# A change to a kernel

A Trainium2 kernel in Tile. Each change is traced through the code before it is run; then its result is given, and at the end why.

## The inputs

From the reference program:

~~~python
D_MODEL = 1024
BATCH = 1
SEQ = 1024
DEPTH = 2
CHUNK = 64
QBLOCK = 64
N_EVEN = (DEPTH + 1) // 2
N_ODD = DEPTH // 2
A_HEADS = 8
A_HEAD_DIM = 64
A_WIDTH = A_HEADS * A_HEAD_DIM
IDX_HEADS = 16
IDX_DIM = 64
TOPK_MAX = 256
REL_BUCKETS = 32
REL_MAX_DIST = 128
B_GROUPS = 8
B_GROUP_DIM = 64
B_WIDTH = B_GROUPS * B_GROUP_DIM
B_CHUNK = 128
C_HEADS = 8
C_KEY_DIM = 128
C_VAL_DIM = 128
C_WIDTH = C_HEADS * C_VAL_DIM
D_FF = 2816
CONV_WIDTH = 3
EPS = 1e-6
AB_SPLITS = (A_WIDTH, A_WIDTH, A_WIDTH, IDX_HEADS * IDX_DIM, IDX_DIM, IDX_HEADS, B_WIDTH, B_WIDTH)
AB_IN = sum(AB_SPLITS)
C_SPLITS = (C_HEADS * C_KEY_DIM, C_HEADS * C_KEY_DIM, C_WIDTH, C_WIDTH)
C_IN = sum(C_SPLITS)
kernel_name = 'hybrid_dsa_gmlp_hgrn2_convffn'
F32 = jnp.float32
_drawn_inputs = setup_inputs
def setup_inputs(seed: int = 0) -> dict:
    key = jax.random.key(seed)
    ks = jax.random.split(key, 19)
    def nrm(k, shape, scale):
        return jax.random.normal(k, shape, F32) * scale
    def gain(k, shape):
        return 1.0 + 0.05 * jax.random.normal(k, shape, F32)
    return {
        'x': nrm(ks[0], (BATCH, SEQ, D_MODEL), 1.0),
        'rel_bias': nrm(ks[1], (REL_BUCKETS, A_HEADS), 0.5),
        'hgrn_lb': nrm(ks[2], (DEPTH, C_HEADS * C_KEY_DIM), 0.5),
        'mix_norm': gain(ks[3], (DEPTH, D_MODEL)),
        'ffn_norm': gain(ks[4], (DEPTH, D_MODEL)),
        'final_norm': gain(ks[5], (D_MODEL,)),
        'ab_w_in': nrm(ks[6], (N_EVEN, D_MODEL, AB_IN), D_MODEL ** -0.5),
        'ab_idx_k_norm': gain(ks[7], (N_EVEN, IDX_DIM)),
        'ab_gmlp_norm': gain(ks[8], (N_EVEN, B_WIDTH)),
        'ab_w_s': nrm(ks[9], (N_EVEN, B_GROUPS, B_CHUNK, B_CHUNK), B_CHUNK ** -0.5),
        'ab_b_s': 1.0 + nrm(ks[10], (N_EVEN, B_GROUPS, B_CHUNK), 0.02),
        'ab_w_out': nrm(ks[11], (N_EVEN, A_WIDTH + B_WIDTH, D_MODEL), (A_WIDTH + B_WIDTH) ** -0.5),
        'c_w_in': nrm(ks[12], (N_ODD, D_MODEL, C_IN), D_MODEL ** -0.5),
        'c_out_norm': gain(ks[13], (N_ODD, C_VAL_DIM)),
        'c_w_out': nrm(ks[14], (N_ODD, C_WIDTH, D_MODEL), C_WIDTH ** -0.5),
        'ffn_w_up': nrm(ks[15], (DEPTH, D_MODEL, 2 * D_FF), D_MODEL ** -0.5),
        'ffn_conv_w': nrm(ks[16], (DEPTH, CONV_WIDTH, 2 * D_FF), CONV_WIDTH ** -0.5),
        'ffn_conv_b': nrm(ks[17], (DEPTH, 2 * D_FF), 0.02),
        'ffn_w_down': nrm(ks[18], (DEPTH, D_FF, D_MODEL), D_FF ** -0.5),
    }
def setup_inputs(seed=0):
    import zlib
    import numpy as np
    out = dict(_drawn_inputs(seed))
    spreads = {}
    factors = {'ab_idx_k_norm': 200.0,
     'ab_gmlp_norm': 9.03,
     'ab_b_s': 19.579,
     'ffn_conv_b': 3.02,
     'rel_bias': 4.486,
     'hgrn_lb': 6.244,
     'ffn_norm': 2.921,
     'c_out_norm': 19.363}
    for name, (base, spread) in spreads.items():
        noise = np.random.default_rng([zlib.crc32(name.encode()), seed]).standard_normal(out[name].shape)
        drawn = base * np.exp(spread * noise) if base else spread * noise
        out[name] = __import__('jax').numpy.asarray(drawn.astype(out[name].dtype))
    for name, factor in factors.items():
        out[name] = (out[name] * factor).astype(out[name].dtype)
    return out
~~~

## The kernel

This version passes the check below. Parts that the changes do not touch are left out, as marked.

~~~python
from contextlib import ExitStack
import numpy as np
import concourse.bass as bass
import concourse.tile as tile
from concourse import bass_utils, mybir
from concourse._compat import with_exitstack
FT = mybir.dt.float32
FR = mybir.dt.float32r
BF = mybir.dt.bfloat16
I32 = mybir.dt.int32
AF = mybir.ActivationFunctionType
OP = mybir.AluOpType
PSUM = bass.MemoryType.PSUM
DRAM = bass.MemoryType.DRAM
P = 128
T = 1024
H = 512
D = 1024
KT = D // P
# ... lines 20 to 25 left out
C_Q, C_K, C_V, C_IQ, C_IK, C_U, C_G = 0, 512, 1024, 1536, 2560, 2640, 3152
# ... lines 27 to 31 left out
def trunk(ctx, tc, a, out):
    nc = tc.nc
    act, dve, pool, pe = nc.scalar, nc.vector, nc.gpsimd, nc.tensor
    def pool_(name, bufs, **kw):
        return tc.tile_pool(name=name, bufs=bufs, reuse_waits="tile", **kw)
    const = ctx.enter_context(tc.tile_pool(name="const", bufs=1, reuse_waits="tile"))
    wpool = ctx.enter_context(tc.tile_pool(name="wpool", bufs=1, reuse_waits="tile"))
    dram = ctx.enter_context(tc.tile_pool(name="dram", bufs=1, space=DRAM))
    mm_ps = ctx.enter_context(tc.tile_pool(name="mm_ps", bufs=2, space=PSUM, reuse_waits="tile"))
    ident = const.tile([P, P], FT, name="ident")
    nc.sync.dma_start(ident, a["c_ident"])
    ones = const.tile([P, P], FT, name="ones")
    dve.memset(ones, 1.0)
    ones_r = const.tile([P, P], FR, name="ones_r")
    dve.tensor_copy(ones_r, ones)
    mhalf = const.tile([P, 8], FT, name="mhalf")
    dve.memset(mhalf, -0.5)
    def bank():
        return mm_ps.tile([P, H], FT, name="bank")
    def pbank():
        return mm_ps.tile([P, H], FT, name="pbank")
    def f(ap):
        return ap.bitcast(FT)
    def weights(src, place, m=1024, on_pool=True):
        raw = wpool.tile([P, 1024], FT, name="raw", bufs=2)[:, 0:m]
        nc.sync.dma_start(place(raw), src)
        hi = wpool.tile([P, 1024], FR, name="whi", bufs=4)[:, 0:m]
        lo = wpool.tile([P, 1024], FR, name="wlo", bufs=4)[:, 0:m]
# ... lines 60 to 65 left out
    def w_cols(w, c0, n=P, on_pool=True):
        src = w.rearrange("(k p) c -> p k c", p=P)[:, :, c0:c0 + n]
        hi, lo = weights(src, lambda r: r.rearrange("p (k c) -> p k c", c=n), KT * n, on_pool)
        return hi.rearrange("p (k c) -> p k c", k=KT), lo.rearrange("p (k c) -> p k c", k=KT)
    def w_wide(w, c0):
        src = w.rearrange("(k p) c -> p k c", p=P)
        r = []
        for h in range(2):
            hi, lo = weights(src[:, 4 * h:4 * h + 4, c0:c0 + 256], lambda t: t.rearrange("p (k c) -> p k c", c=256))
            hv, lv = hi.rearrange("p (k c) -> p k c", c=256), lo.rearrange("p (k c) -> p k c", c=256)
            r += [(hv[:, k], lv[:, k]) for k in range(4)]
        return r
# ... lines 78 to 89 left out
    def columns(rows, name, dma=nc.scalar):
        n = sum(r.shape[0] for r in rows)
        st = const.tile([P, P], FT, name="cst")
        at = 0
# ... lines 94 to 96 left out
        pt = bank()
        pe.transpose(pt[:, 0:n], st[0:n, :], ident[0:n, 0:n])
        c = const.tile([P, n], FT, name="col_" + name)
# ... lines 100 to 102 left out
    xd = [dram.tile([P, T], FT, name=f"xd{k}") for k in range(KT)]
# ... lines 104 to 106 left out
    def tables():
        with tc.tile_pool(name="lbp", bufs=1, reuse_waits="tile") as lp:
# ... lines 109 to 116 left out
            dve.tensor_tensor(out=sm, in0=p0[:, 0:1], in1=p0[:, 1:2], op=OP.add)
            dve.reciprocal(sm, sm)
            dve.tensor_tensor(out=p0, in0=p0, in1=sm.to_broadcast([8, 2, P]), op=OP.mult)
            dve.tensor_tensor(out=lbo[:, 0:1], in0=p0[:, 0:1], in1=p0[:, 1:2], op=OP.add)
            dve.tensor_tensor(out=lbo[:, 0:1], in0=lbo[:, 0:1], in1=p0[:, 0:1], op=OP.subtract)
            dve.tensor_scalar(out=lbo[:, 1:2], in0=lbo[:, 0:1], scalar1=-1.0, scalar2=1.0, op0=OP.mult, op1=OP.add)
            for r in range(2):
                nc.sync.dma_start(lbd[r].rearrange("(k p) -> k p", p=P), lbo[:, r])
        with tc.tile_pool(name="tb", bufs=1) as tb:
# ... lines 126 to 130 left out
            for c in range(3):
                o = bank()
# ... lines 133 to 136 left out
    def pow_rstd(r, s, scale, eng=dve):
        n = r.shape[-1]
        eng.tensor_scalar(out=r, in0=s, scalar1=scale, scalar2=EPS, op0=OP.mult, op1=OP.add)
        pool.tensor_tensor(out=r, in0=r, in1=mhalf[:, 0:n], op=OP.pow)
    def rstd(acc, scale, npool):
        s = bank()
        for i in range(4):
            pe.matmul(s[:, i * P:(i + 1) * P], acc[:, i * P:(i + 1) * P], ones, start=True, stop=True)
        r = npool.tile([P, 4], FT, name="r4")
        pow_rstd(r, s.rearrange("p (i c) -> p i c", c=P)[:, :, 0], scale)
        return r
    def on_all(r, npool):
        rh, rl = (npool.tile([P, 4], FR, name=n) for n in ("r4h", "r4l"))
        dve.tensor_copy(rh, r)
        dve.tensor_tensor(out=rl, in0=r, in1=f(rh), op=OP.subtract)
        o = bank()
        for n, v in enumerate((rh, rl)):
            dg = npool.tile([P, H], FR, name=f"dg{n}", bufs=1)
            dve.tensor_tensor(out=dg.rearrange("p (i c) -> p i c", c=P), in0=ident.unsqueeze(1).to_broadcast([P, 4, P]),
# ... lines 156 to 178 stand in the diff
        return (big.tile([P, KT, H], FR, name=f"bhi{hf}"), big.tile([P, KT, H], FR, name=f"blo{hf}"))
    def fm(o, wt, src, cols):
        for k in range(KT):
            mm3(o, (wt[0][:, k], wt[1][:, k]), (src[0][:, k, cols], src[1][:, k, cols]), k == 0, k == KT - 1)
    def tmaj(o, wt, src, i):
        h_ = src[i // 4]
        c = slice(i % 4 * P, i % 4 * P + P)
        for k in range(KT):
            mm3(o, (h_[0][:, k, c], h_[1][:, k, c]), wt[k], k == 0, k == KT - 1)
    mix0 = ctx.enter_context(ExitStack())
    h = [pair(0), pair(1)]
    with pool_("xp", 1) as xp:
        mcol = columns([a["mix_norm"].rearrange("l (k p) -> (l k) p", p=P)], "m", nc.sync)
        g_mix = (mcol[:, 0:8], mcol[:, 8:16])
        xin = []
        for i in range(8):
            xin.append(xp.tile([P, D], FT, name="xin", bufs=8))
            (nc.sync, nc.scalar)[i % 2].dma_start(xin[i], a["x"][0, i * P:(i + 1) * P, :])
        for hf in range(2):
            dg = []
            for i in range(4):
                t = xp.tile([P, D], FT, name="xs", bufs=2)
                ss = xp.tile([P, 1], FT, name="ss", bufs=4)
                act.activation(t, xin[4 * hf + i], AF.Square, accum_out=ss)
                pow_rstd(ss, ss, 1.0 / D)
                dg.append(xp.tile([P, P], FT, name="dg", bufs=8))
                dve.tensor_scalar(out=dg[i], in0=ident, scalar1=ss, scalar2=None, op0=OP.mult)
            for k in range(KT):
                pt = bank()
                for i in range(4):
                    pe.matmul(pt[:, i * P:(i + 1) * P], xin[4 * hf + i][:, k * P:(k + 1) * P], dg[i], start=True, stop=True)
                g = g_mix[0][:, k:k + 1]
# ... lines 211 to 213 left out
        for hf in range(2):
            for k in range(KT):
# ... lines 216 to 223 left out
    g_ffn, g_fin = (gcol[:, 0:8], gcol[:, 8:16]), gcol[:, 16:24]
# ... lines 225 to 232 left out
    acc = [None, None] + [tri(P * (i + 1)) for i in range(2, 8)]
# ... lines 234 to 238 left out
    with tc.tile_pool(name="idx", bufs=1, reuse_waits="tile") as ip, tc.tile_pool(name="idx2", bufs=2, reuse_waits="tile") as ip2:
# ... lines 240 to 242 left out
        wt = w_cols(w_ab, C_IK, 80, on_pool=False)
        ikw = ip.tile([80, T], FT, name="ikw")
        for hf in range(2):
            o = pbank()
            fm(o[0:80, :], wt, h[hf], slice(0, H))
            act.activation(ikw[:, halves[hf]], o[0:80, :], AF.Copy)
        tm = ip.tile([P, 8, 80], FT, name="tm")
        for g in range(2):
            o = bank()
# ... lines 252 to 257 left out
        sq = ip.tile([P, 8, 64], FT, name="sq")
        dve.tensor_tensor(out=sq, in0=tm[:, :, 0:64], in1=tm[:, :, 0:64], op=OP.mult)
        ss = ip.tile([P, 8], FT, name="ss")
        dve.tensor_reduce(out=ss, in_=sq, axis=mybir.AxisListType.X, op=OP.add)
        pow_rstd(ss, ss, 1.0 / 64)
# ... lines 263 to 266 left out
        ka = ip.tile([P, T], FR, name="ka")
        kb = ip.tile([P, T], FR, name="kb")
        for g in range(2):
            o = bank()
            for i in range(4):
                pe.transpose(o[:, i * P:(i + 1) * P], ik2[:, 4 * g + i].rearrange("p s d -> p (s d)"), ident)
            for s, (h_, l_) in enumerate(((ka, kb), (kb, ka))):
                r = slice(64 * s, 64 * s + 64)
# ... lines 275 to 277 left out
        for m in range(8):
# ... lines 279 to 282 left out
            wt = w_cols(w_ab, C_IQ + m * P)
            qs = [ip2.tile([P, 768], FR, name=f"iq{e}") for e in range(2)]
            for hf, n in ((0, 256), (1, 512)):
                o = pbank()
                fm(o[:, 0:n], wt, h[hf], slice(H - n, H))
                c = slice(0, 256) if hf == 0 else slice(256, 768)
                for e in range(2):
                    r, z = slice(64 * e, 64 * e + 64), slice(64 - 64 * e, 128 - 64 * e)
                    act.activation(qs[e][r, c], o[r, 0:n], AF.Copy)
                    dve.tensor_tensor(out=qs[e][z, c], in0=o[r, 0:n], in1=f(qs[e][r, c]), op=OP.subtract)
            for i in range(2, 8):
                n = P * (i + 1)
                for e in range(2):
# ... lines 296 to 303 left out
                    if hd == 0:
                        dve.tensor_scalar(out=acc[i], in0=rl[:, 0:n], scalar1=iw[:, i, 0:1], scalar2=None, op0=OP.mult)
                    else:
                        dve.scalar_tensor_tensor(out=acc[i], in0=rl[:, 0:n], scalar=iw[:, i, hd:hd + 1], in1=acc[i],
                                                 op0=OP.mult, op1=OP.add)
        for i in range(2, 8):
            dve.memset(acc[i][0:64, i * P + 64:(i + 1) * P], NEG)
    vp = mix0.enter_context(tc.tile_pool(name="vp", bufs=1, reuse_waits="tile"))
    qd = [dram.tile([P, T], FT, name=f"qd{m}") for m in range(4)]
    kd = [dram.tile([P, T], FT, name=f"kd{m}") for m in range(4)]
    op0 = mix0.enter_context(pool_("op0", 1))
    def operands(hd, op, raws):
        m, e = hd // 2, hd % 2
        src_q, src_k = qd[m][64 * e:64 * e + 64, :], kd[m][64 * e:64 * e + 64, :]
        hi_ = slice(64, 128)
        sq, ka = (op.tile([P, T], FR, name=f"{n}{e}") for n in ("sq", "ska"))
        kb = op.tile([P, T], FR, name=f"skb{e}")
# ... lines 321 to 323 left out
        act.activation(sq, qq, AF.Copy, scale=-0.125)
        dve.scalar_tensor_tensor(out=sq[hi_], in0=qq[hi_], scalar=-0.125, in1=f(sq[hi_]), op0=OP.mult,
# ... lines 326 to 331 left out
        return sq, ka, kb
    def bias_of(hd, op):
        bias = op.tile([P, T], FT, name=f"bias{hd % 2}")
        nc.sync.dma_start(bias, bass.AP(ts_d[hd].tensor, ts_d[hd].offset + 127, [[1152, P], [1, T]]))
        return bias
    with pool_("gm2", 2) as gp2, pool_("gm", 1) as gp, pool_("bis", 2) as bp, pool_("up", 1) as up_:
# ... lines 338 to 342 left out
        for g in range(2):
            ws = gp2.tile([P, 4, P], FT, name="ws", bufs=1)
            nc.scalar.dma_start(ws, a["ab_w_s"][0, 4 * g:4 * g + 4].rearrange("g i j -> i g j"))
            o = bank()
# ... lines 347 to 353 left out
        for dst, c0 in ((vg, C_G), (u, C_U)):
            for c in range(2):
                wt = w_wide(w_ab, c0 + 256 * c)
                for hf in range(2):
                    o = twobank().rearrange("p (i n) -> p i n", n=256)
                    for i in range(4):
                        tmaj(o[:, i], wt, h, 4 * hf + i)
                    for i in (0, 2):
# ... lines 362 to 364 left out
                        act.activation(t, o[:, i:i + 2], AF.Square, scale=GELU_A)
                        act.activation(t, t, AF.Identity, bias=ones[:, 0:1])
                        pool.tensor_tensor(out=t, in0=t, in1=z, op=OP.mult)
                        act.activation(t, t, AF.Tanh, scale=GELU_B)
                        act.activation(t, t, AF.Identity, bias=ones[:, 0:1])
                        pool.tensor_tensor(out=z, in0=t, in1=z, op=OP.mult)
            if dst is vg:
                for i in range(8):
                    t = gp2.tile([P, 512], FT, name="gs", bufs=1)
                    act.activation(t, vg[:, i], AF.Square, accum_out=ss[:, i:i + 1])
                pow_rstd(ss, ss, 0.25 / 512, pool)
# ... lines 376 to 379 left out
        def spatial(g):
            o = bank()
            ov = o.rearrange("p (n c) -> p n c", c=64)
            pe.matmul(ov, wst[:, g], vg[:, :, 64 * g:64 * g + 64], start=True, stop=True)
            t = gp2.tile([P, 8, 64], FT, name="gs", bufs=1)
            act.activation(t, ov, AF.Identity, bias=bs[:, g:g + 1])
            pool.tensor_tensor(out=u[:, :, 64 * g:64 * g + 64], in0=t, in1=u[:, :, 64 * g:64 * g + 64], op=OP.mult)
        for m in range(4):
            for c0, dd in ((C_Q, qd), (C_K, kd)):
                wt = w_cols(w_ab, c0 + m * P)
                t = gp2.tile([P, T], FT, name="qk")
                o = twobank()
                for hf in range(2):
                    fm(o[:, halves[hf]], wt, h[hf], slice(0, H))
                act.activation(t, o, AF.Copy)
                nc.sync.dma_start(dd[m], t)
                spatial(2 * m + (dd is kd))
        v_t = vp.tile([P, 8, 512], FT, name="v_t")
        for c in range(2):
            wt = w_wide(w_ab, C_V + 256 * c)
            for hf in range(2):
                o = twobank().rearrange("p (i n) -> p i n", n=256)
                for i in range(4):
                    tmaj(o[:, i], wt, h, 4 * hf + i)
                act.activation(v_t[:, 4 * hf:4 * hf + 4, 256 * c:256 * c + 256], o, AF.Copy)
        ops = operands(0, op0, lambda: gp2.tile([P, T], FT, name="qk"))
# ... lines 406 to 410 left out
        def count(i, cand):
# ... lines 412 to 414 left out
            dve.tensor_scalar(out=junk[:, 0:n], in0=acc[i], scalar1=cand, scalar2=None, op0=OP.is_ge, op1=OP.add,
# ... lines 416 to 436 left out
        for i in range(2, 8):
# ... lines 438 to 440 left out
            r = gp2.tile([P, T], FT, name="qk")
            need = bp.tile([P, 1], FT, name="need")
            dve.tensor_scalar(out=g[:, 0:n], in0=acc[i], scalar1=t_, scalar2=None, op0=OP.is_gt, op1=OP.add, accum_out=need)
            dve.tensor_scalar(out=need, in0=need, scalar1=-1.0, scalar2=float(TOPK), op0=OP.mult, op1=OP.add)
            dve.tensor_scalar(out=e[:, 0:n], in0=acc[i], scalar1=t_, scalar2=None, op0=OP.is_equal)
            dve.tensor_tensor_scan(out=r[:, 0:n], data0=ones[:, 0:1].to_broadcast([P, n]), data1=e[:, 0:n], initial=0.0, op0=OP.mult, op1=OP.add)
            dve.scalar_tensor_tensor(out=e[:, 0:n], in0=r[:, 0:n], scalar=need, in1=e[:, 0:n], op0=OP.is_le, op1=OP.mult)
            dve.scalar_tensor_tensor(out=mask[i], in0=g[:, 0:n], scalar=-1.0, in1=e[:, 0:n], op0=OP.add, op1=OP.add)
# ... lines 449 to 452 left out
        for hf in range(2):
            for c in range(4):
                o = pbank() if c % 2 else bank()
# ... lines 456 to 458 left out
    with tc.tile_pool(name="at", bufs=1, reuse_waits="tile") as ap1, tc.tile_pool(name="at2", bufs=2, reuse_waits="tile") as ap2:
# ... lines 460 to 462 left out
        def line():
            turn[0] += 1
            return f(wpool.tile([P, T], FR, name="whi" if turn[0] % 2 else "wlo", bufs=4))
        def probabilities(sq, ka, kb, bias, i):
            n = P * (i + 1)
            s = twobank()
            for c0, cn in chunks(n):
                q_ = sq[:, i * P:i * P + P]
# ... lines 471 to 477 left out
            dve.tensor_tensor_reduce(out=l[:, 0:n], in0=s[:, 0:n], in1=bias[:, 896 - i * P:896 - i * P + n],
                                     scale=1.0, scalar=-NEG, op0=OP.add, op1=OP.min, accum_out=mn)
# ... lines 480 to 484 left out
        def transposed(hd, i, l):
            n = P * (i + 1)
            all_, pts = None if hd % 2 else tri(n), []
            for g in range(0, i + 1, 4):
                o = bank()
# ... lines 490 to 495 left out
                pts.append(pt)
            return pts
        def values(m, i, pts, o):
            ts = slice(i % 4 * P, i % 4 * P + P)
# ... lines 500 to 507 left out
        with tc.manual_schedule(engines={mybir.EngineType.PE}):
            for t in range(len(steps) + 3):
                if t < len(steps):
# ... lines 511 to 515 left out
                    if ii[0] == 0 and hd < 7:
                        ops = operands(hd + 1, ap1 if hd % 2 == 0 else op0,
                                       lambda: wpool.tile([P, T], FT, name="raw", bufs=2)) + (bias_of(hd + 1, ap1),)
                if 2 <= t < len(steps) + 2:
                    hd, ii = steps[t - 2]
                    for i in ii:
                        pts[hd, i] = transposed(hd, i, ls.pop((hd, i)))
                if t >= 3 and steps[t - 3][0] % 2:
                    hd, ii = steps[t - 3]
                    for i in ii:
                        if i % 4 == 0:
                            yo = pbank()
                        values(hd // 2, i, (pts.pop((hd - 1, i)), pts.pop((hd, i))), yo)
# ... lines 529 to 531 left out
    def out_proj(hf, w, y, place, rp, stored=False, between=None):
        for m in range(KT):
            if between and m in between:
                between[m]()
            wt = w_cols(w, m * P)
            xo = rp.tile([P, H], FT, name="xo", bufs=2)
            nc.scalar.dma_start(xo, xd[m][:, halves[hf]])
            o = pbank()
            fm(o, wt, y[hf], slice(0, H))
            dve.tensor_tensor(out=xo if stored else place(m), in0=o, in1=xo, op=OP.add)
            if stored:
                nc.sync.dma_start(xd[m][:, halves[hf]], xo)
    def ffn(l, xt, h, fp, dn_ps, after, first, filler):
# ... lines 545 to 547 left out
        halo = fp.tile([P, 2 * NJ, 2], FT, name="halo", bufs=1)
        def conv(c, wt, hf):
            o = pbank() if turn[0] % 2 else bank()
            turn[0] += 1
            fm(o, wt, h[hf], slice(0, H))
            y = fp.tile([P, H], FT, name="cy", bufs=4)
            act.activation(y, o, AF.Identity, scale=cw2[:, c:c + 1], bias=cb[:, c:c + 1])
            mac = lambda d, s_, w: dve.scalar_tensor_tensor(out=d, in0=s_, scalar=w[:, c:c + 1], in1=d, op0=OP.mult,
                                                            op1=OP.add)
# ... lines 557 to 564 left out
        def up(j, hfs, gs):
            wa = w_cols(wu, j * P)
            wb = w_cols(wu, DFF + j * P)
            ya = {hf: conv(j, wa, hf) for hf in hfs}
            for hf in hfs:
                yb = conv(NJ + j, wb, hf)
                act.activation(ya[hf], ya[hf], AF.Silu)
                dve.tensor_tensor(out=yb, in0=ya[hf], in1=yb, op=OP.mult)
                hi = fp.tile([P, H], FR, name="ghi", bufs=6)
                lo = fp.tile([P, H], FR, name="glo", bufs=6)
                act.activation(hi, yb, AF.Copy)
                pool.tensor_tensor(out=lo, in0=yb, in1=f(hi), op=OP.subtract)
                gs[hf].append((hi, lo))
        def down(js, hfs, gs):
            ws = [w_row(wd, j * P) for j in js]
            for hf in hfs:
                for m in range(KT):
                    o = dn_ps.tile([P, H], FT, name="dn")
                    c = slice(m * P, m * P + P)
# ... lines 584 to 605 stand in the diff
            hn = []
            for hf in range(2):
                if hf < first:
                    for k in range(KT):
                        nc.sync.dma_start(xt[hf][:, k], xd[k][:, halves[hf]])
# ... lines 611 to 643 stand in the diff
    hpp = mix1.enter_context(tc.tile_pool(name="hpp", bufs=2, reuse_waits="tile"))
    ex_pool = mix1.enter_context(tc.tile_pool(name="ex_pool", bufs=2, space=PSUM, reuse_waits="tile"))
    lv_pool = mix1.enter_context(tc.tile_pool(name="lv_pool", bufs=2, space=PSUM, reuse_waits="tile"))
    tmat = hc.tile([P, 832], FR, name="tmat")
    aft = hc.tile([P, P], FR, name="aft")
    for dst, src in ((tmat, a["c_tmat"]), (aft, a["c_after"])):
        raw = f(hpp.tile([P, 4, 256], FR, name="ll")).rearrange("p c n -> p (c n)")[:, 0:src.shape[1]]
        nc.scalar.dma_start(raw, src)
        act.copy(dst, raw)
    lmask = hc.tile([P, 7 * 64], I32, name="lmask")
    nc.scalar.dma_start(lmask, a["c_lmask"])
    gco = hc.tile([P, 1], FT, name="gco")
    dve.tensor_scalar(out=gco, in0=g_co, scalar1=0.25, scalar2=None, op0=OP.mult)
    yd = [dram.tile([P, T], FT, name=f"yd{k}") for k in range(6)]
    state = [None] * 8
    y = []
    odd = lambda ap: ap.rearrange("p (n two) -> p n two", two=2)[:, :, 1]
    second = lambda ap, w: ap.rearrange("p (b two w) -> p b two w", two=2, w=w)[:, :, 1]
    class Group:
        def __init__(self, hf, hp):
            self.hf, self.hp = hf, hp
            self.qs, self.gs, self.kT, self.gq, self.kh, self.oS, self.sq2 = ([None, None] for _ in range(7))
            self.wt = {}
        def silu(self, c0, e, nm, bufs, o=None):
            wt = w_cols(wc, c0 + (2 * self.hp + e) * P)
            o = pbank() if o is None else o
            fm(o, wt, h[self.hf], slice(0, H))
            t = hpp.tile([P, H], FT, name=f"{nm}{e}", bufs=bufs)
            act.activation(t, o, AF.Tanh, scale=0.5)
            dve.scalar_tensor_tensor(out=t, in0=t, scalar=1.0, in1=o, op0=OP.add, op1=OP.mult)
# ... lines 674 to 676 left out
        def gate(self, e):
            early = self is groups[7]
            self.gs[e] = self.silu(3072, e, "q" if early else "gt", 2 if early else 1)
        def wide(self, c0, n, o):
            if n == 0:
                self.wt[c0] = w_wide(wc, c0 + 256 * self.hp)
            for d in range(2):
                tmaj(o[:, 256 * d:256 * d + 256], self.wt[c0], h, 4 * self.hf + 2 * n + d)
            return o.rearrange("p (c n) -> p c n", c=2)
        def forget(self, n, o=None):
            if n == 0:
                self.lb = hpp.tile([P, 2, 256], FT, name="lb", bufs=1)
                for r in range(2):
                    nc.scalar.dma_start(self.lb[:, r], lbd[r:r + 1, 256 * self.hp:256 * self.hp + 256].to_broadcast([P, 256]))
                self.k_t = hpp.tile([P, 4, 256], FT, name="k_t", bufs=1)
                self.lh, self.ll = (hpp.tile([P, 4, 256], FR, name=m) for m in ("lh", "ll"))
                self.i_t = hpp.tile([P, 4, 256], FT, name="i_t")
            bc = lambda r: self.lb[:, r:r + 1].to_broadcast([P, 2, 256])
            g, k = self.i_t[:, 2 * n:2 * n + 2], self.k_t[:, 2 * n:2 * n + 2]
            o = self.wide(1024, n, pbank()) if o is None else o.rearrange("p (c n) -> p c n", c=2)
            act.activation(g, o, AF.Sigmoid)
            dve.tensor_tensor(out=g, in0=g, in1=bc(1), op=OP.mult)
            dve.tensor_tensor(out=g, in0=g, in1=bc(0), op=OP.add)
            dve.tensor_scalar(out=k, in0=g, scalar1=-1.0, scalar2=1.0, op0=OP.mult, op1=OP.add)
        def logs(self):
            g = self.i_t
            act.activation(g, g, AF.Ln)
            act.activation(self.lh, g, AF.Copy)
            pool.tensor_tensor(out=self.ll, in0=g, in1=f(self.lh), op=OP.subtract)
        def value(self, n, o=None):
            o = self.wide(2048, n, pbank() if o is None else o)
            act.activation(self.i_t[:, 2 * n:2 * n + 2], o, AF.Copy)
        def key_turn(self, e):
            t = self.kT[e] = hw.tile([P, H], FT, name=f"kT{e}")
            o = bank()
            for c in range(4):
                pe.transpose(o[:, c * P:c * P + P], self.k_t[:, c, P * e:P * e + P], ident)
            act.copy(t, o)
            q, t = self.qs[e], hw.tile([P, 256], FT, name=f"gq{e}")
# ... lines 716 to 718 left out
        def key_end(self, n):
            o = bank()
            t = self.kh[n] = hw.tile([P, 2, 256], FT, name="kh")
            for d in range(2):
                od = o[:, 256 * d:256 * d + 256]
                pe.matmul(od, aft, self.lh[:, 2 * n + d], start=True, stop=False)
                pe.matmul(od, aft, self.ll[:, 2 * n + d], start=False, stop=True)
            act.activation(t, o.rearrange("p (c n) -> p c n", c=2), AF.Exp)
            dve.tensor_tensor(out=t, in0=t, in1=self.k_t[:, 2 * n:2 * n + 2], op=OP.mult)
        def exponents(self, c, e):
            ce = slice(P * e, P * e + P)
            ex = hw.tile([P, 7, P], FT, name="ex", bufs=NEX)
            for n, w in enumerate((H, 320)):
                ep = ex_pool.tile([P, H], FT, name="ep")
                cs = slice(H * n, H * n + w)
                pe.matmul(ep[:, 0:w], self.lh[:, c, ce], tmat[:, cs], start=True, stop=False)
                pe.matmul(ep[:, 0:w], self.ll[:, c, ce], tmat[:, cs], start=False, stop=True)
                act.activation(ex.rearrange("p l t -> p (l t)")[:, cs], ep[:, 0:w], AF.Exp)
            return self, c, e, ex
        def operands(self, c, e, ex):
            q_, k_ = self.qs[e][:, c * P:c * P + P], self.kT[e][:, c * P:c * P + P]
            kl = hw.tile([P, 6, P], FT, name="kl")
            dl = hw.tile([P, 2], FT, name="dl", bufs=4)
            for l0, nk in ((0, 4), (4, 2)):
                x = ex[:, l0:l0 + nk]
                dve.tensor_tensor(out=kl[:, l0:l0 + nk], in0=x, in1=k_.unsqueeze(1).to_broadcast([P, nk, P]), op=OP.mult)
                if l0 == 0:
                    dve.tensor_copy(dl[:, 0:1], ex[:, 0, P - 1:P])
                dve.tensor_tensor(out=x, in0=x, in1=q_.unsqueeze(1).to_broadcast([P, nk, P]), op=OP.mult)
            dve.tensor_copy(dl[:, 1:2], ex[:, 6, 63:64])
            dve.tensor_tensor(out=dl[:, 0:1], in0=dl[:, 0:1], in1=dl[:, 1:2], op=OP.mult)
# ... lines 750 to 759 stand in the diff
            t = f(hw.tile([P, H], FR, name="dg1", bufs=1))
            nc.sync.dma_start(t, yd[k][:, halves[self.hf]])
            return lambda: split(y[self.hf][0][:, k], y[self.hf][1][:, k], t)
        def spread(self, e):
            r = self.sq2[e]
            rh, rl = (hw.tile([P, 4], FR, name=n) for n in ("r4h", "r4l"))
            dve.tensor_copy(rh, r)
            dve.tensor_tensor(out=rl, in0=r, in1=f(rh), op=OP.subtract)
            self.dg = [hw.tile([P, H], FR, name=f"dg{n}", bufs=1) for n in range(2)]
            for d, v in zip(self.dg, (rh, rl)):
                dve.tensor_tensor(out=d.rearrange("p (i c) -> p i c", c=P), in0=ident.unsqueeze(1).to_broadcast([P, 4, P]),
                                  in1=f(v).unsqueeze(2).to_broadcast([P, 4, P]), op=OP.mult)
        def broadcast(self):
            self.row = bank()
            for n in range(2):
                pe.matmul(self.row, ones_r, self.dg[n], start=n == 0, stop=n == 1)
        def finish(self, e):
            hf, gs, k = self.hf, self.gs[e], 2 * self.hp + e
            dve.scalar_tensor_tensor(out=gs, in0=self.row, scalar=gco, in1=gs, op0=OP.mult, op1=OP.mult)
            dve.tensor_tensor(out=gs, in0=self.oS[e], in1=gs, op=OP.mult)
            if len(y) > hf:
                split(y[hf][0][:, k], y[hf][1][:, k], gs)
            else:
                nc.sync.dma_start(yd[k][:, halves[hf]], gs)
    def levels(G, c, e, ex, kl, dl, q_, k_):
        at = hw.tile([P, P], FT, name="at")
        for n in (1, 0):
# ... lines 787 to 789 left out
            for l in range(4 * n, 7 if n else 4):
                ls = slice((l - 4 * n) * P, (l - 4 * n) * P + P)
                if l < 6:
                    pe.matmul(lv[:, ls], kl[:, l], ex[:, l], start=True, stop=True)
                else:
                    pe.matmul(lv[:, ls][:, 0:64], k_, G.gq[e][:, 64 * c:64 * c + 64], start=True, stop=True)
            if n:
                dve.tensor_tensor(out=at, in0=lv[:, 3 * P:], in1=ident, op=OP.mult)
            for l in range(4 * n, 7 if n else 4):
                w, ls = LEVELS[l], slice((l - 4 * n) * P, (l - 4 * n) * P + P)
# ... lines 800 to 806 left out
        return G, c, e, ex, dl, at
    def output(G, c, e, ex, dl, at):
        hd, ce, cc = 2 * G.hp + e, slice(P * e, P * e + P), slice(c * P, c * P + P)
        if c == 0:
            G.oS[e] = hw.tile([P, H], FT, name=f"oS{e}")
        ok = bank()
        o, kv = ok[:, 0:P], ok[:, P:2 * P]
        last = G.hf == 1 and c == 3
        if not last:
            pe.matmul(kv, G.kh[c // 2][:, c % 2, ce], G.i_t[:, c, ce], start=True, stop=True)
        if state[hd] is not None:
            pe.matmul(o, state[hd], ex[:, 6], start=True, stop=False)
        pe.matmul(o, G.i_t[:, c, ce], at, start=state[hd] is None, stop=True)
        act.copy(G.oS[e][:, cc], o)
        if not last:
            if state[hd] is None:
                state[hd] = hc.tile([P, P], FT, name=f"st{hd}")
                dve.tensor_copy(state[hd], kv)
            else:
# ... lines 826 to 832 stand in the diff
        o = pbank()
# ... lines 834 to 839 stand in the diff
    for n in range(2):
        G.forget(n, fg[n])
    G.logs()
    for n in range(2):
        G.value(n, lv_pool.tile([P, H], FT, name="lv"))
    G.query(0, ex_pool.tile([P, H], FT, name="ep"))
    with tc.manual_schedule(engines={mybir.EngineType.PE, mybir.EngineType.DVE, mybir.EngineType.Activation}):
        G.key_turn(0)
        G.key_end(0)
        ops = [G.operands(*G.exponents(0, 0)[1:])]
        G.query(1, pbank())
        G.key_turn(1)
        ats = [levels(*ops.pop(0))]
        ops.append(G.operands(*G.exponents(0, 1)[1:]))
        for s, (G, c, e) in enumerate(steps):
            g, p = s // 8, s % 8
# ... lines 856 to 863 stand in the diff
                L.broadcast()
            if p == 6 and N:
                N.key_end(0)
            if s + 2 < len(steps):
                n = steps[s + 2]
                x = n[0].exponents(*n[1:])
# ... lines 870 to 875 stand in the diff
                (N.forget, N.query, N.value, G.gate)[p // 2](p % 2)
# ... lines 877 to 887 stand in the diff
            if p < 2 and L:
# ... lines 889 to 897 stand in the diff
    G.finish(0)
    out_chunk(7)
# ... lines 900 to 905 stand in the diff
        for k in range(KT):
            sq = npool.tile([P, H], FT, name="nsq") if k else accn
# ... lines 908 to 919 stand in the diff
            nc.scalar.dma_start(g_row[0], a["final_norm"].rearrange("(o d) -> o d", o=1).to_broadcast([P, D]))
        def rest():
            for n in range(2):
                ds = slice(n * H, n * H + H)
                for i in range(4):
                    o = bank() if i % 2 and not hf else dn_ps.tile([P, H], FT, name="dn") if hf and i < 3 else pbank()
                    for k in range(4):
                        pe.transpose(o[:, k * P:(k + 1) * P], x_[:, 4 * n + k, i * P:(i + 1) * P], ident)
                    if hf and i % 2:
                        act.activation(ot[:, i, ds], o, AF.Copy, scale=r[:, i:i + 1])
                        pool.tensor_tensor(out=ot[:, i, ds], in0=ot[:, i, ds], in1=g_row[0][:, ds], op=OP.mult)
                    else:
                        dve.scalar_tensor_tensor(out=ot[:, i, ds], in0=o, scalar=r[:, i:i + 1], in1=g_row[0][:, ds],
                                                 op0=OP.mult, op1=OP.mult)
# ... lines 934 to 942 stand in the diff
_OUTS = [((1, 1024, 1024), 'float32')]
def constants():
    c = {}
    c["c_ident"] = np.eye(P, dtype=np.float32)
    diff = np.arange(1152) - 1023
    n = np.abs(diff)
    large = 8 + sum((n >= t).astype(np.int64) for t in (12, 16, 23, 32, 46, 64, 91))
    bucket = np.where(diff > 0, 16, 0) + np.where(n < 8, n, large)
    c["c_onehot"] = (np.arange(32)[:, None] == bucket[None, :]).astype(np.float32)
    c["c_bits"] = np.tile((1 << np.arange(32, dtype=np.int64)).astype(np.uint32).view(np.int32)[None], (P, 1))
    u, t = np.arange(P)[:, None], np.arange(P)[None, :]
    cols, msk = [], []
    for w in LEVELS:
        mid = t // (2 * w) * (2 * w) + w
        if w > 1:
            cols.append(np.where(t >= mid, (u >= mid) & (u <= t), (u > t) & (u < mid)))
        m = (u // (2 * w) == t // (2 * w)) & (u % (2 * w) < w)
        msk.append(m[:, np.arange(P) % (2 * w) >= w])
    cols.append((u <= t)[:, 0:64])
# ... lines 962 to 965 left out
def kernel(**inputs):
# ... lines 967 to 979 left out
    for i, (shape, dtype) in enumerate(_OUTS):
        dt = _mybir.dt.from_np(_np.dtype(dtype))
        outs.append(nc.dram_tensor(f"out_{i}_dram", shape, dt, kind="ExternalOutput").ap())
# ... lines 983 to 987 left out
~~~

## The check

Each version is built for the chip and then run in the instruction-level simulator with its race detector on. The run must end, and the outputs must be finite and agree with the reference within bounds. A version can fail by a data race, a semaphore race, a deadlock, NaN or inf, wrong values, a read of memory that it has not written, or a refusal by the build. The simulator fills memory that was never written with NaN and refuses most reads of bytes that still belong to an earlier tile. Tile gives a tile its slot at its first write; tiles of one tag take their slots in the order in which the code first writes them, while other ready work may be reordered; a deadlock over slots is found when the kernel is built. The race detector takes semaphore waits and drains, with what follows from them, as order. Queue order serves between TensorE's matmuls and transposes, except in the row-tile case below; on another engine it does not order a compute instruction's write after an earlier compute instruction's read, whatever the distance. It also counts as data races, when nothing orders them, two engines on one PSUM bank and 32-partition quadrant, reads included; two matmuls from different row tiles of one tiling mode into one bank and quadrant; and two Pool instructions in which different Q7 cores both read or both write the same 16 partitions, the cores being counted from each operand's start partition. A wait on an engine's compute instruction covers its earlier compute instructions. Most reads of SBUF or PSUM bytes last written under another tensor's name are refused, padding included.

## Change 1, to the kernel above

~~~diff
--- before.py
+++ after.py
@@ -156,23 +156,26 @@
                               in1=f(v).unsqueeze(2).to_broadcast([P, 4, P]), op=OP.mult)
             pe.matmul(o, ones_r, dg, start=n == 0, stop=n == 1)
         return o
-    def norm(xs, g, hp, npool):
+    def norm(xs, g, hp, npool, r4=None):
         hh, hl = hp
-        acc = npool.tile([P, H], FT, name="nacc")
-        for k in range(KT):
-            sq = acc if k == 0 else npool.tile([P, H], FT, name="nsq")
-            act.activation(sq, xs[k], AF.Square)
-            if k:
-                dve.tensor_tensor(out=acc, in0=acc, in1=sq, op=OP.add)
-        r4 = rstd(acc, 1.0 / D, npool)
+        r4 = [r4] if r4 is not None else []
+        if not r4:
+            acc = npool.tile([P, H], FT, name="nacc")
+            for k in range(KT):
+                sq = acc if k == 0 else npool.tile([P, H], FT, name="nsq")
+                act.activation(sq, xs[k], AF.Square)
+                if k:
+                    dve.tensor_tensor(out=acc, in0=acc, in1=sq, op=OP.add)
+        def middle():
+            r4.append(rstd(acc, 1.0 / D, npool))
         def rest():
-            r = on_all(r4, npool)
+            r = on_all(r4[0], npool)
             for k in range(KT):
                 t = npool.tile([P, H], FT, name="nt")
                 dve.scalar_tensor_tensor(out=t, in0=xs[k], scalar=g[:, k:k + 1], in1=r, op0=OP.mult, op1=OP.mult)
                 act.activation(hh[:, k], t, AF.Copy)
                 dve.tensor_tensor(out=hl[:, k], in0=t, in1=f(hh[:, k]), op=OP.subtract)
-        return rest
+        return middle, rest
     big = ctx.enter_context(tc.tile_pool(name="big", bufs=1, reuse_waits="tile"))
     halves = [slice(0, H), slice(H, T)]
     def pair(hf):
@@ -584,22 +587,24 @@
                     for n, (w_, g_) in enumerate(zip(ws, gs[hf])):
                         mm3(o, (w_[0][:, c], w_[1][:, c]), g_, n == 0, n == len(js) - 1)
                     dve.tensor_tensor(out=xt[hf][:, m], in0=xt[hf][:, m], in1=o, op=OP.add)
-        done, todo = [], [first]
+        done, todo, late = [], list(first), []
         for js, hfs in [((0, 1), (0,))] + [((j, j + 1), (0, 1)) for j in range(2, NJ, 2)] + [((0, 1), (1,))]:
             gs = {0: [], 1: []}
             for j in js:
                 up(j, hfs, gs)
-                while todo:
-                    todo.pop()()
-            down(js, hfs, gs)
+                if late:
+                    down(*late.pop())
+                elif todo:
+                    todo.pop(0)()
+            if hfs == (0,):
+                late.append((js, hfs, gs))
+            else:
+                down(js, hfs, gs)
             if js[1] == NJ - 1:
-                r, rest = after(0)
+                r, *todo = after(0)
                 done.append(r)
-                todo.append(rest)
-        r, rest = after(1)
-        between = filler()
-        rest()
-        return done + [r], between
+        r, middle, rest = after(1)
+        return done + [r], filler(middle, rest)
     def out_and_ffn(l, w_out, y, after, filler, first=0):
         with pool_("xpool", 1) as xpool, pool_("np1", 2) as npool:
             xt = [xpool.tile([P, KT, H], FT, name=f"xt{hf}") for hf in range(2)]
@@ -611,33 +616,29 @@
                 else:
                     out_proj(hf, w_out, y, lambda m: xt[hf][:, m], npool, between=between if hf else None)
                 hn.append(pair(hf))
-                rests = []
-                sums = lambda hf=hf: rests.append(norm([xt[hf][:, k] for k in range(KT)], g_ffn[l], hn[hf], npool))
-                if hf < first:
-                    between = {3: sums, 5: lambda: rests.pop()()}
-                else:
-                    sums()
-                    between = {2: rests[0]}
+                parts = norm([xt[hf][:, k] for k in range(KT)], g_ffn[l], hn[hf], npool, r4_c if hf < first else None)
+                between = {4: parts[1]} if hf < first else {1: parts[0], 3: parts[1]}
             with pool_("fp", 2) as fp, pool_("dn_ps", 4, space=PSUM) as dn_ps:
-                r = ffn(l, xt, hn, fp, dn_ps, lambda hf: after(xt[hf], hf, npool, dn_ps), rests[0], filler)
+                r = ffn(l, xt, hn, fp, dn_ps, lambda hf: after(xt[hf], hf, npool, dn_ps), parts, filler)
             return r
     def next_layer(x_, hf, npool, dn_ps):
         for k in range(KT):
             nc.sync.dma_start(xd[k][:, halves[hf]], x_[:, k])
         hp = pair(hf)
         h1.append(hp)
-        return hp, norm([x_[:, k] for k in range(KT)], g_mix[1], hp, npool)
+        return hp, *norm([x_[:, k] for k in range(KT)], g_mix[1], hp, npool)
     wc = a["c_w_in"][0]
-    def forget(hf, hp):
-        wt = w_wide(wc, 1024 + 256 * hp)
+    def forget(middle, rest):
+        wt = w_wide(wc, 1024)
         r = []
         for c in range(0, 4, 2):
             r.append(pbank())
             for d in range(2):
-                tmaj(r[-1][:, 256 * d:256 * d + 256], wt, h1, 4 * hf + c + d)
+                tmaj(r[-1][:, 256 * d:256 * d + 256], wt, h1, c + d)
+            (rest if c else middle)()
         return r
     h1 = []
-    h, fg = out_and_ffn(0, a["ab_w_out"][0], y, next_layer, lambda: forget(0, 0))
+    h, fg = out_and_ffn(0, a["ab_w_out"][0], y, next_layer, forget)
     mix1 = ctx.enter_context(ExitStack())
     hw = mix1.enter_context(tc.tile_pool(name="hw", bufs=2, reuse_waits="tile"))
     hc = mix1.enter_context(tc.tile_pool(name="hc", bufs=1, reuse_waits="tile"))
@@ -750,10 +751,11 @@
             dve.tensor_scalar(out=ex[:, 6, 64:P], in0=ex[:, 0, 64:P], scalar1=dl[:, 1:2], scalar2=None, op0=OP.mult)
             dve.tensor_tensor(out=ex[:, 6, 0:64], in0=ex[:, 6, 0:64], in1=q_[:, 0:64], op=OP.mult)
             return self, c, e, ex, kl, dl[:, 0:1], q_, k_
+        def squares(self, e):
+            self.sq = f(hw.tile([P, H], FR, name="dg0", bufs=1))
+            act.activation(self.sq, self.oS[e], AF.Square)
         def sums(self, e):
-            sq = f(hw.tile([P, H], FR, name="dg0", bufs=1))
-            act.activation(sq, self.oS[e], AF.Square)
-            self.sq2[e] = rstd(sq, 0.25 / P, hw)
+            self.sq2[e] = rstd(self.sq, 0.25 / P, hw)
         def fetch(self, k):
             if len(y) == self.hf:
                 y.append(pair(self.hf))
@@ -826,7 +828,7 @@
                 dve.scalar_tensor_tensor(out=state[hd], in0=state[hd], scalar=dl, in1=kv, op0=OP.mult, op1=OP.add)
     def out_chunk(m):
         wt = w_cols(a["c_w_out"][0], m * P)
-        nm = ("ll", "k_t", "lh", "i_t", "k_t", "lh", "ll", "k_t")[m]
+        nm = ("ll", "k_t", "lh", "k_t", "k_t", "lh", "ll", "k_t")[m]
         xo = hpp.tile([P, 4, 256], FR if nm[0] == "l" else FT, name=nm, bufs=1 if nm == "k_t" else 2)
         xo = (f(xo) if nm[0] == "l" else xo).rearrange("p c n -> p (c n)")[:, 0:H]
         nc.sync.dma_start(xo, xd[m][:, halves[0]])
@@ -834,6 +836,9 @@
         fm(o, wt, y[0], slice(0, H))
         dve.tensor_tensor(out=xo, in0=o, in1=xo, op=OP.add)
         nc.sync.dma_start(xd[m][:, halves[0]], xo)
+        act.activation(sq_c if m else sums_c, xo, AF.Square)
+        if m:
+            dve.tensor_tensor(out=sums_c, in0=sums_c, in1=sq_c, op=OP.add)
     groups = [Group(hf, hp) for hf in range(2) for hp in range(4)]
     steps = [(g, c, e) for g in groups for c in range(4) for e in range(2)]
     G = groups[0]
@@ -856,8 +861,8 @@
             N = groups[g + 1] if g < 7 else None
             L = groups[g - 1] if g else None
             back = None
-            if g in (4, 5, 7) and p in (2, 3, 6, 7) and not (g == 5 and p > 3):
-                back = (G if g == 7 else groups[3]).fetch((p - 2 if p < 4 else p - 4) + (4 if g == 5 else 0))
+            if g in (4, 5, 7) and p in (2, 5, 6, 7) and not (g == 5 and p > 5):
+                back = (G if g == 7 else groups[3]).fetch((2, 5, 6, 7).index(p) + (4 if g == 5 else 0))
             if p == 0:
                 G.key_end(1)
             if p in (4, 5) and L:
@@ -870,6 +875,10 @@
                 ops.append(n[0].operands(*x[1:]))
             if p in (4, 5) and L:
                 L.finish(p - 4)
+            if p in (3, 4) and L:
+                L.spread(p - 3)
+            if p < 2 and L:
+                L.squares(p)
             if p == 2 and N:
                 N.logs()
             if N:
@@ -877,11 +886,12 @@
             elif p < 2:
                 G.gate(p)
             else:
+                if p == 2:
+                    spare = hpp.tile([P, 4, 256], FT, name="i_t").rearrange("p c n -> p (c n)")
+                    sums_c, sq_c = spare[:, 0:H], spare[:, H:T]
                 out_chunk(p - 2)
             if back:
                 back()
-            if p in (3, 4) and L:
-                L.spread(p - 3)
             output(*ats.pop(0))
             if ops:
                 ats.append(levels(*ops.pop(0)))
@@ -889,9 +899,10 @@
                 L.sums(p)
             if p in (3, 4) and N:
                 N.key_turn(p - 3)
-            if p == 7 and not N:
-                G.sums(0)
+        G.squares(0)
+        G.sums(0)
     out_chunk(6)
+    G.squares(1)
     G.sums(1)
     G.spread(0)
     G.broadcast()
@@ -900,6 +911,8 @@
     G.spread(1)
     G.broadcast()
     G.finish(1)
+    r4_c = const.tile([P, 4], FT, name="r4_c")
+    dve.tensor_copy(r4_c, rstd(sums_c, 1.0 / D, hw))
     mix1.close()
     def finish(x_, hf, npool, dn_ps):
         accn = npool.tile([P, H], FT, name="nacc")
@@ -908,12 +921,13 @@
             act.activation(sq, x_[:, k], AF.Square)
             if k:
                 dve.tensor_tensor(out=accn, in0=accn, in1=sq, op=OP.add)
-        s4 = bank()
-        for i in range(4):
-            c = slice(i * P, i * P + P)
-            pe.matmul(s4[:, c], accn[:, c], ones, start=True, stop=True)
         r = npool.tile([P, 4], FT, name="r4")
-        pow_rstd(r, s4.rearrange("p (i c) -> p i c", c=P)[:, :, 0], 1.0 / D)
+        def middle():
+            s4 = bank()
+            for i in range(4):
+                c = slice(i * P, i * P + P)
+                pe.matmul(s4[:, c], accn[:, c], ones, start=True, stop=True)
+            pow_rstd(r, s4.rearrange("p (i c) -> p i c", c=P)[:, :, 0], 1.0 / D)
         ot = f(big.tile([P, KT, H], FR, name=f"blo{hf}")).rearrange("p k t -> p (k t)").rearrange("p (i d) -> p i d", d=D)
         if hf == 0:
             g_row.append(npool.tile([P, D], FT, name="g_row", bufs=1))
@@ -934,9 +948,12 @@
                     t0 = hf * H + i * P
                     dst = out[0] if len(out.shape) == 3 else out
                     (nc.scalar if i % 2 else nc.sync).dma_start(dst[t0:t0 + P, ds], ot[:, i, ds])
-        return None, rest
+        return None, middle, rest
+    def last(middle, rest):
+        middle()
+        rest()
     g_row = []
-    out_and_ffn(1, a["c_w_out"][0], y, finish, lambda: None, first=1)
+    out_and_ffn(1, a["c_w_out"][0], y, finish, last, first=1)
 _INS = ['x', 'rel_bias', 'hgrn_lb', 'mix_norm', 'ffn_norm', 'final_norm', 'ab_w_in', 'ab_idx_k_norm', 'ab_gmlp_norm',
         'ab_w_s', 'ab_b_s', 'ab_w_out', 'c_w_in', 'c_out_norm', 'c_w_out', 'ffn_w_up', 'ffn_conv_w', 'ffn_conv_b',
         'ffn_w_down']
~~~

### Trace

1. Hunks in order.
- `norm`: optional `r4`; returns `middle` (rstd) and `rest`. Tags nacc, nsq, r4, dg0/dg1, bank.
- `ffn`: `todo = list(first)`; the first `down` is deferred through `late`; `filler(middle, rest)`. Tags ghi/glo, whi/wlo, dn.
- `out_and_ffn`: `between` is {4: rest} or {1: middle, 3: rest}; `parts` goes to `ffn`.
- `next_layer` and `forget`: unpacked return; `middle` and `rest` run between the two pbanks.
- `squares` split out of `sums` (dg0, bufs 1).
- `out_chunk`: m=3 moves from i_t to k_t; it adds an ACT Square and a DVE add into `sums_c`.
- Loop: fetch at p = 2, 5, 6, 7; spread earlier in the step; squares at p = 0, 1; an i_t tile `spare` is split into `sums_c`/`sq_c`.
- Tail: `G.squares(0)`, `G.sums(0)` after the loop; `G.squares(1)`; const tile `r4_c`.
- `finish`: matmuls and rstd move into `middle`; `last` calls both parts.

2. `norm`. With `r4=None` the list is empty, `acc` is built, and `middle` appends before `rest` reads `r4[0]`. With `r4_c` the list holds one entry and `acc` is unbound. Is `middle` ever called then? That half gets `{4: parts[1]}`, so only `rest` runs. By the end of the hf loop `parts` belongs to hf=1, whose `r4` is None in both layers (`hf < first` is false for hf=1). The unbound name is never reached.

3. `ffn`, first trips. js=(0,1), hfs=(0,): after up(0) `late` is empty, so `middle` pops; after up(1) `rest` pops; then `late.append`. js=(2,3), hfs=(0,1): up(2) reads h[1], which `rest` has already written in code order; then `late` runs `down((0,1),(0,),gs)`; up(3); down(2,3).
ghi/glo have 6 slots: 2 from (0,1), 2 from up(2), late down frees the first 2, 2 from up(3). The peak is six even before that release. up(4) reuses the slots that the late down read, and that down precedes it in code and needs no later ghi tile. No slot cycle follows.
whi/wlo have 4: two for `wa`, `wb`, two for the late `w_row`s, each pair consumed at once.

4. `ffn`, middle and last trips. A middle trip finds `late` and `todo` empty and calls `down` directly. At js=(20,21), `js[1] == NJ - 1` if NJ is 22 (2816/128), so `r, *todo = after(0)` gives two parts. xt[0] has by then had its late down. The final ((0,1),(1,)) pops `middle` after up(0), `rest` after up(1). That `rest` writes bhi0/blo0 (or `ot` in blo0); h[0] was last read at js=(20,21). Then `after(1)` and `filler`. Every part is called once, in order.

5. `out_and_ffn`. Layer 0: `out_proj(1)` calls `middle` at m=1, `rest` at m=3; `rest` writes hn[0]=pair(0), whose earlier content y[0] was last read in `out_proj(0)`. Layer 1: `rest` at m=4 writes pair(0) after `out_chunk(7)` read y[0]. xt[0] is modified only by `down`, later than this `rest`. The same holds for xt[1]: its first down is (2,3).

6. `forget`. c=0: pbank, tmaj with i=0,1 from h1[0]; `middle`. c=2: second pbank, i=2,3; `rest`. The old call was `forget(0, 0)`, so 4*hf+c+d gives the same i. Both pbank slots stay held for `fg`. Could `middle` or `rest` want a pbank? `rstd` and `on_all` both use `bank()`. h1[0] was written by the loop's `rest`.

7. dg0 order. p=0: squares(0), then `L.sums(0)` at the step's end; p=1: squares(1), whose slot needs the p=0 matmuls, earlier on PE; sums(1); p=3: spread(0); p=4: broadcast, then spread(1); p=5: broadcast. `self.sq` is overwritten only after its sum is traced. oS: output at step s serves step s (ats starts with one entry), so L.oS[0] and oS[1] end at p=6 and p=7 of L's group. squares at p=0 and 1 read complete tiles, and oS has two slots against G's own at p=0.

8. dg1 order, the riskiest part. At p=5 `fetch` comes before `L.broadcast()`, while spread(1)'s dg1 from p=4 is still to be read by that broadcast. Does this deadlock with one slot? The fetch's first write is an SP DMA, and SP is not in the manual engines. It needs release of spread(1)'s dg1, thus the p=5 broadcast on PE. That broadcast needs DVE's spread(1) from p=4 and a bank, and nothing before it on PE, DVE or ACT reads the fetched tile: the split is in `back()`, later in the step. The tag's first writes keep code order. p=6 and p=7 follow the previous split; the next p=2 fetch precedes p=3 spread. No cycle.

9. Fetch indices. g=4: k=0..3; g=5: p=2→4, p=5→5; p>5 excluded. g=7: 0..3. y[hf] is still appended at p=2, before finish at p=4, 5, so k=6,7 (hf 0) and 4..7 (hf 1) split directly. k=5 lands at g=5, well before out_chunk(0) at g=7 p=2. For hf 1, `G.gate` reads h[1] last at p=1 of g=7; pair(1) is written from p=2.

10. Spread in p=3/4. It stands after `L.finish(p - 4)`, so at p=4 broadcast(0) and finish(0) precede spread(1). r4 for e=0 and e=1 (two slots) are written at p=0, 1.

11. `spare`. i_t has two slots: group 7's, read by `output` to the end, and group 6's, last read at step 55. `spare` takes the latter at g=7 p=2. Was out_chunk m=3 another claimant? Its tag is now k_t. k_t (bufs 1): group 7's last reader is `key_end(1)` at p=0; m=1, 3, 4, 7 then take turns, each released by its store DMA and the ACT Square that reads it. No wait on something later arises.

12. Sums. m=0 writes all of `sums_c` by ACT; m=1..7 write all of `sq_c` by ACT, then DVE adds. Views are 0:512 and 512:1024 of one tile, so no unwritten bytes are read. `xo` is read after the DVE add, and is the very value stored to xd and loaded as xt[0]. All eight m run: 0..5 in the loop, 6 and 7 after. Both operands of the new ops are fp32 SBUF. The sum is right in value.

13. `r4_c`. `rstd(sums_c, 1.0 / D, hw)` follows out_chunk(7) and precedes `mix1.close()`; hw's third r4 takes sums(0)'s slot, read by spread(0) earlier. The copy writes all [P,4] before layer 1's `on_all`. It adds sixteen bytes per partition to const, before padding; no full total can be formed from the printed lines.

14. Tail and `finish`. squares(0), sums(0) sit inside the schedule after step 63; squares(1) takes dg0 after sums(0)'s matmuls; out_chunk(6)'s ll slot is unchanged. `r` in `finish` is first written in `middle`, and every caller runs `middle` before `rest`. PSUM tiles keep their tags, so Tile's bank tracking applies; the Trainium skill's collision rule concerns two engines on one bank and quadrant, and no new unguarded sharing appears.

15. Weighing. No fault was found. The riskiest new access is the p=5 fetch into dg1, closed by `L.broadcast()` not depending on it and by the split waiting in `back()`. Residual doubt lies in left-out lines and SBUF totals. The forecast is a pass.

Verdict before the run: it passes the check (chance of passing: 87 in 100).

### Result

The version passed the check. It also gave the right result on a Trainium2 chip.

## Why change 1 passed

A near version deadlocked:

~~~text
DeadlockException: Deadlock detected!
Tile whi_17402 (needed by I-17404, InstTensorScalarPtr from kernel.py::61) is waiting for a slot of tag 'whi' (without tag= or offset=, a tile's tag is its name) of pool 'wpool' (bufs=4); all of that tag's slots are held by whi_16992, whi_16998, whi_17222, whi_17304.
Tile dg1_16879 (needed by I-16881, InstTensorTensor from kernel.py::772) is waiting for a slot of tag 'dg1' (without tag= or offset=, a tile's tag is its name) of pool 'hw' (bufs=1); all of that tag's slots are held by dg1_16852.
[cut]
~~~

From that version to this one:

~~~diff
--- before.py
+++ after.py
@@ -597,5 +597,5 @@
                 elif todo:
                     todo.pop(0)()
-            if todo:
+            if hfs == (0,):
                 late.append((js, hfs, gs))
             else:
@@ -862,6 +862,6 @@
             L = groups[g - 1] if g else None
             back = None
-            if g in (4, 5, 7) and p in (2, 3, 6, 7) and not (g == 5 and p > 3):
-                back = (G if g == 7 else groups[3]).fetch((p - 2 if p < 4 else p - 4) + (4 if g == 5 else 0))
+            if g in (4, 5, 7) and p in (2, 5, 6, 7) and not (g == 5 and p > 5):
+                back = (G if g == 7 else groups[3]).fetch((2, 5, 6, 7).index(p) + (4 if g == 5 else 0))
             if p == 0:
                 G.key_end(1)
~~~

The tightest spot is tag `dg1` in `hw`, `bufs=1`. `fetch` and `spread` both write it, and this change moves `L.spread(p - 3)` from after `back()` to before it.

The near version kept `p in (2, 3, 6, 7)`. At p = 3 the fetched tile took the slot, and only the split in `back()` reads it. `L.spread(0)` came in between and needed the same slot on DVE, whose order `manual_schedule` fixes; `back()` stood behind it. The message fits: `dg1_16879`, needed by I-16881, an InstTensorTensor as in `spread`, waits while `dg1_16852` (likely the fetched tile) holds the slot. The `whi` line is likely a consequence: stalled queues no longer release weights.

`p in (2, 5, 6, 7)` keeps the two users apart. At p = 2, 6 and 7 no spread runs. At p = 5 the fetch waits only for `L.broadcast()` to read spread(1)'s tile, and that needs nothing from the fetch. In the kernel before, spread followed `back()`, which protected p = 3.

Deciding rule, from the check's slot order and the code: with one slot, a tile's last reader must not stand behind the next tile's first write on an ordered queue.

The trace in hindsight. Step 8 decided it: it followed `dg1` through the p = 4 spread, the p = 5 fetch, broadcast and `back()`, and noted that the p = 2 fetch comes before the p = 3 spread. The near version's deadlock at p = 3 confirms that this was the real risk. One detail of step 1 is false: in `forget` only `middle` runs between the two pbanks; `rest` runs after the second one's products, as step 6 has it. Step 8 rests partly on the body of `split`, which is not printed; the pass settles that at the build. The pass also settles the SBUF total that step 13 left open.

To carry over. When a write to a single-slot tag is moved across another user of that tag under a manual schedule, check for each trip that the first tile's last reader does not stand behind the second tile's first write on an ordered queue.
